# A change to a kernel

A Trainium2 kernel in raw Bass. Each change is traced through the code before it is run; then its result is given, and at the end why.

## The inputs

From the reference program:

~~~python
D_MODEL = 1024
BATCH = 1
SEQ = 256
DEPTH = 2
MLA_HEADS = 8
MLA_NOPE = 64
MLA_ROPE = 32
MLA_V = 64
MLA_Q_RANK = 768
MLA_KV_RANK = 256
DSA_HEADS = 4
DSA_DIM = 64
IDX_HEADS = 8
IDX_DIM = 32
DSA_TOPK_MAX = 256
RET_HEADS = 4
RET_DK = 64
RET_DV = 64
RET_CHUNK = 128
D_FF = 4 * D_MODEL
ROPE_THETA = 10000.0
EPS = 1e-6
Q_BLOCK = 128
MIX_WIDTH = MLA_HEADS * MLA_V + DSA_HEADS * DSA_DIM + RET_HEADS * RET_DV
MLA_COLS = (MLA_Q_RANK, MLA_KV_RANK, MLA_ROPE)
DSA_COLS = (DSA_HEADS * DSA_DIM, DSA_DIM, DSA_DIM, IDX_HEADS * IDX_DIM, IDX_DIM, IDX_HEADS)
RET_COLS = (RET_HEADS * RET_DK, RET_HEADS * RET_DK, RET_HEADS * RET_DV, RET_HEADS * RET_DV)
SPLITS = MLA_COLS + DSA_COLS + RET_COLS
IN_WIDTH = sum(SPLITS)
DEPTH_2 = 1
ATT_PATTERNS = ((128, 1), (512, 4), (2048, 16))
N_ATT_GROUPS = 3
HEADS_PER_GROUP = 4
ATT_HEADS = N_ATT_GROUPS * HEADS_PER_GROUP
HEAD_DIM = 64
ATT_WIDTH = ATT_HEADS * HEAD_DIM
ATT_OUT_WIDTH = HEADS_PER_GROUP * HEAD_DIM
RWKV_HEADS = 8
def setup_inputs(seed=0):
    out = dict(first_inputs(seed))
    for name, value in second_inputs(seed + 1).items():
        if name != "x":
            out[name + "_2"] = value
    return out
def setup_inputs(seed=0):
    import zlib
    import numpy as np
    out = dict(_drawn_inputs(seed))
    spreads = {}
    factors = {'q_norm_gain_2': 3.31,
     'k_norm_gain_2': 5.541,
     'rwkv_ln_b_2': 4.073,
     'b_group_router_2': 56.13,
     'b_expert_router_2': 3.072}
    for name, (base, spread) in spreads.items():
        noise = np.random.default_rng([zlib.crc32(name.encode()), seed]).standard_normal(out[name].shape)
        drawn = base * np.exp(spread * noise) if base else spread * noise
        out[name] = jnp.asarray(drawn.astype(out[name].dtype))
    for name, factor in factors.items():
        out[name] = (out[name] * factor).astype(out[name].dtype)
    return out
~~~

## The kernel

This version passes the check below. Parts that the changes do not touch are left out, as marked.

~~~python
from contextlib import ExitStack
import numpy as np
import concourse.bass as bass
import concourse.mybir as mybir
from concourse.alu_op_type import AluOpType as ALU
F32 = mybir.dt.float32
F32R = mybir.dt.float32r
ACT = mybir.ActivationFunctionType
AX = mybir.AxisListType
def col_blocks(width):
    return [(c, min(512, width - c)) for c in range(0, width, 512)]
P = 128
SEQ, D = 256, 1024
T = SEQ // P
# ... lines 15 to 18 left out
MLA_H, NOPE, ROPE, MLA_V = 8, 64, 32, 64
# ... lines 20 to 26 left out
IN_COLUMNS = (("cq", Q_RANK), ("ckv", KV_RANK), ("kr", ROPE), ("aq", DSA_H * DSA_E), ("ak", DSA_E), ("av", DSA_E), ("qi", IDX_H * IDX_E),
# ... lines 28 to 36 left out
ATT_W = ATT_H * ATT_E
PATTERNS = ((128, 1), (512, 4), (2048, 16))
BUCKETS, REL_MAX = 32, 2048
RW_H, RW_E = 8, 64
RW_W = RW_H * RW_E
LORA_W, LORA_A, LORA_G = 64, 64, 160
C_R, C_K, C_V, C_XW, C_XA, C_XG, RW_IN = np.cumsum([0, RW_W, RW_W, RW_W, LORA_W, LORA_A, LORA_G]).tolist()
GN_EPS = 64e-5
GATE_W = 2 * D
EG, EPG, D_EXP = 4, 8, 512
NE = EG * EPG
# ... lines 48 to 54 stand in the diff
PIECE = 2048
RAWS, SPLITS = 3, 3
PIECE2 = 1024
RAWS2, SPLITS2 = 6, 4
LOW_STEP = 512
IN_BLOCKS = col_blocks(C_CQ) + [(C_CQ + c, w) for c, w in col_blocks(IN_W - C_CQ)]
IN_PARTS = [1 if KD * w <= PIECE else 2 for _, w in IN_BLOCKS]
class Units:
    def __init__(self, full, read_act, read_dve, plan):
        self.full, self.read = full, {"A": read_act, "V": read_dve}
        self.u, last, cnt = {}, {}, {"A": 0, "V": 0}
        for stage, i, bank, eng in plan:
            banks = bank if isinstance(bank, tuple) else (bank,)
# ... lines 68 to 72 left out
class UnitView:
    def __init__(self, units, eng, psum, turn=None):
# ... lines 75 to 81 left out
    def bank(self, key):
        banks = self.U.u[key][1]
        return self.ps[:, banks[0]:banks[-1] + 1, :].rearrange("p b w -> p (b w)")
    def begin(self, key):
        prev = self.U.u[key][4]
        for eng in "AV":
            self._wait_count(eng, max((c for e, c in prev if e == eng), default=0))
        return self.bank(key)
# ... lines 90 to 93 left out
    def finish(self, key, ins):
        self.issued += 1
        assert self.U.u[key][0] == self.issued, (key, self.issued)
        ins.then_inc(self.U.full, 1)
    def wait_full(self, key):
        if self.U.u[key][0] > self.seen["full"]:
            self.seen["full"] = self.U.u[key][0]
            self.e.wait_ge(self.U.full, self.full_count(key))
        return self.bank(key)
    def emptied_by(self, key, ins, eng):
        n, bank, want, idx, _ = self.U.u[key]
        self.emptied[eng] += 1
        assert want == eng and idx == self.emptied[eng], (key, want, eng, idx, self.emptied)
        ins.then_inc(self.U.read[eng], 1)
    def wait_emptied(self, *keys):
        for eng in "AV":
            idx = [self.U.u[key][3] for key in keys if self.U.u[key][2] == eng]
            if idx:
                self._wait_count(eng, max(idx))
# ... lines 113 to 115 left out
        self.u, cnt, last = {}, {"A": 0, "V": 0}, {}
        for key, bank, eng in plan:
# ... lines 118 to 121 left out
        for key, bank, eng in plan:
# ... lines 123 to 131 left out
    def full_at(self, key, ago=0):
        return (self.body + (1 - ago)) * self.U.n + self.U.u[key][0]
    def begin(self, key):
        eng, idx, ago = self.U.u[key][4]
        self.e.wait_ge(self.U.read[eng], (self.body + (1 - ago)) * self.U.cnt[eng] + idx)
        return self.bank(key)
    def finish(self, key, ins):
        ins.then_inc(self.U.full, 1)
    def wait_full(self, key, ago=0):
        self.e.wait_ge(self.U.full, self.full_at(key, ago))
        return self.bank(key)
    def emptied_by(self, key, ins):
        ins.then_inc(self.U.read[self.U.u[key][2]], 1)
    def wait_emptied(self, key, ago=0):
        _, _, eng, idx, _ = self.U.u[key]
        self.e.wait_ge(self.U.read[eng], (self.body + (1 - ago)) * self.U.cnt[eng] + idx)
class Signal:
    def __init__(self, sem, per_turn):
        self.sem, self.per_turn = sem, per_turn
    def wait(self, eng, k, turn=None):
        eng.wait_ge(self.sem, k if turn is None else turn * self.per_turn + k)
class WeightRing:
    def __init__(self, loaded, blocks, first_slot=0):
        self.loaded, self.blocks = loaded, blocks
        self.where, per = {}, [0] * SLOTS
# ... lines 157 to 164 left out
        self.per, self.last = per, held
# ... lines 166 to 187 left out
    def wait_lo(self, eng, j, turn, ago=0):
# ... lines 189 to 207 left out
GROUPS = [(True, t, (h, h + 2)) for t in range(T) for h in range(2)] + \
# ... lines 209 to 221 left out
    plan = interleave("tr1", 4, (0, 1, 2, 3), "V")
# ... lines 223 to 259 left out
CORE = [(t, par) for t in range(T) for par in range(2)]
PROJ_RW, PROJ_QKV, PROJ_GATE = (T * len(b) for b in (RW_BLOCKS, QKV_BLOCKS, GATE_BLOCKS))
def second_plan():
    plan = interleave("tr1", 4, (0, 1, 2, 3), "V")
# ... lines 264 to 271 left out
    for i in range(NA + 2):
        if i < NA:
            plan.append(("S", i, ((0, 1), (2, 3))[i % 2], "A"))
        if 1 <= i <= NA:
            plan.append(("PT", i - 1, (4, 5) if i < NA else (0, 1), "A"))
        if i >= 2:
            plan.append(("O", i - 2, 6 if i <= NA else 4, "V"))
        if i in CUM_AT:
            plan.append(("cum", CUM_AT[i], 7, "V"))
# ... lines 281 to 297 stand in the diff
        plan += [("U", 2 * t + i, 4 * i + 1, "A") for i in range(2)]
        plan += [("yrw", 0, 7, "V")] if t else []
        plan += [] if t else [("yatt", 3, 3, "V")]
# ... lines 301 to 319 left out
def in_columns(w):
    ends = np.cumsum([0] + [n for _, n in IN_COLUMNS])
    at = {name: slice(ends[i], ends[i + 1]) for i, (name, _) in enumerate(IN_COLUMNS)}
# ... lines 323 to 332 left out
def second_columns(name):
    kind, b, i = name
    first_col, blocks = {"qkv": (0, QKV_BLOCKS), "rw": (3 * ATT_W, RW_BLOCKS), "gate": (3 * ATT_W + RW_IN, GATE_BLOCKS)}[kind]
# ... lines 336 to 338 left out
def piece_offsets(pieces, shape):
    at, out = 0, {}
# ... lines 341 to 344 left out
def by_partition(w):
    n, rows, cols = w.shape
    return np.asarray(w).reshape(n, rows // P, P, cols).transpose(0, 2, 1, 3).reshape(n, P, -1)
def second_weights():
    blocks = [(("att_out", 0), ("yatt", 2 * T - 1)), (("rwkv_out", 0), ("yrw", 2 * T - 1))]
# ... lines 350 to 354 left out
TURNS = NE // EPT
# ... lines 356 to 361 left out
    plan = []
# ... lines 363 to 366 left out
def shape_tables():
# ... lines 368 to 381 left out
    before, mid = (i[:, None] <= i[None, :]), (i < P // 2)[:, None]
    c["cum_incl"] = DECAY_RATE * (before.astype(float) - mid)
    c["cum_excl"] = DECAY_RATE * ((i[:, None] < i[None, :]).astype(float) - mid)
    c["halves"] = DECAY_RATE * np.concatenate([mid, ~mid], axis=1)
    c["minus_strict"] = -1.0 * (i[:, None] < i[None, :])
    c["incl"] = 1.0 * before
# ... lines 388 to 396 stand in the diff
                   * np.float32(BUCKETS - exact)).astype(np.int32)
    bucket = np.where(d < exact, np.maximum(d, 0), np.minimum(far, BUCKETS - 1)).astype(int)
    hot = np.zeros((P, 384))
    hot[bucket, np.arange(384)] = 1.0
    c["bucket_hot"] = hot
    for g, (win, dil) in enumerate(PATTERNS):
        hot[BUCKETS + g * HPG:BUCKETS + (g + 1) * HPG] = np.where((d >= 0) & (d <= win) & (d % dil == 0), 0.0, MASKED)
    c["flip"] = np.eye(P)[::-1]
    c["gap"] = np.zeros((P, 126))
    c["places"] = np.tile(np.arange(SLOTS_E), (P, 1))
    c["rank"] = np.tile(np.arange(EPG, 0, -1), (P, 1))
# ... lines 408 to 414 stand in the diff
               ("ln_b", RW_W), ("q_gain", GRP * ATT_E), ("k_gain", GRP * ATT_E), ("g_final", D), ("b_route", EG + NE)):
    ROWS[_n] = (_at, _w)
    _at += _w
def pack(tables, names):
    return np.ascontiguousarray(np.concatenate([tables[n] for n in names], axis=1))
def offsets(tables, names):
    at, out = 0, {}
# ... lines 422 to 425 left out
def program(nc, io, out):
    tables = shape_tables()
    with ExitStack() as ctx:
        def sb(name, words, rows=P):
            return ctx.enter_context(nc.sbuf_tensor(name, [rows, words], F32))
        def sem(name):
            return ctx.enter_context(nc.semaphore(name))
# ... lines 433 to 480 left out
        hTs = sb("hTs", KD * SEQ)
        hT = hTs[:].rearrange("p (k s) -> p k s", k=KD)
        ring = sb("ring", SLOTS * SLOT)
        psum = ctx.enter_context(nc.psum_tensor("psum", [P, 8, 512], F32))
# ... lines 485 to 490 left out
        def second(name):
            o, w = second_at[name]
            return phase_c[:, o:o + w]
        ident, causal = shared("ident"), shared("causal")
        def slot(s, n=SLOT):
            return ring[:, s * SLOT:s * SLOT + n]
        def area(o, n):
            return arena1[:, o:o + n]
# ... lines 499 to 511 left out
        left = area(20112, 256)
# ... lines 513 to 533 left out
        def area(o, n):
            return arena2[:, o:o + n]
# ... lines 536 to 557 left out
        loraT = area(28736, 3 * SEQ).rearrange("p (j s) -> p j s", j=3)
        att = hTs[:, 0:512].rearrange("p (t w) -> p t w", t=T)
# ... lines 560 to 568 stand in the diff
        rw_sq = bufK.rearrange("p t (h e) -> p (t h) e", e=RW_E)
        w_route = area(29248, KD * (EG + NE)).rearrange("p (k n) -> p k n", k=KD)
# ... lines 571 to 585 left out
        zeros, ones = area(17984, P), area(18112, P)
# ... lines 587 to 606 left out
        LW = SplitWeights(layer_pieces(), LU, raw_loaded, sem("weights_hi"), {"P": sem("weights_lo_pool"), "V": sem("weights_lo_dve")},
# ... lines 608 to 655 left out
        qk_ready = sem("qk_ready")
        att_max = sem("att_max")
# ... lines 658 to 664 stand in the diff
        o_ready = sem("o_ready")
        mixed = sem("mixed")
# ... lines 667 to 669 left out
        EU = RoundUnits(sem("moe_unit_full"), sem("moe_emptied_act"), sem("moe_emptied_dve"), moe_plan())
        moe_loaded = [sem(f"moe_loaded{s}") for s in range(MOE_SLOTS)]
        resident_loaded = [sem(f"resident_loaded{j}") for j in range(4)]
        fills_ready = sem("fills_ready")
# ... lines 674 to 677 left out
        last_loaded = [[sem(f"last_loaded{i}_{q_}") for q_ in range(parts - 1)] for i, parts in enumerate(LAST_PARTS)]
# ... lines 679 to 705 left out
        def split_low(W, eng, j, turn):
# ... lines 707 to 709 left out
            step = LOW_STEP if W is LW and eng_name == "P" and W.pieces[j][0][:2] != ("in", 0) else n
# ... lines 711 to 721 left out
        def _(sp):
# ... lines 723 to 779 left out
            for load in loads:
# ... lines 781 to 790 left out
                else:
                    dst, src, s = first_turn[load[0]]
                    sp.dma_start(dst, src).then_inc(moe_loaded[s], 16)
            sp.wait_ge(turns_ready, 1)
            stage_of = lambda s, half: (("gate", half), ("up", half), ("y", half, 1))[s // EPT]
            def next_matrices(first_expert, read, half):
                for dst, src, s in matrices(first_expert):
                    if s % EPT == 0:
                        read.wait_full(stage_of(s, half))
                    sp.dma_start(dst, src).then_inc(moe_loaded[s], 16)
            first = RoundView(EU, sp, psum, 0)
            freed = 0
            for i, parts in enumerate(FIRST_PARTS):
                n = SLOT // parts
                for q_ in range(parts):
# ... lines 806 to 810 left out
                    for dst, src, s in list(matrices(EPT))[EPT * i:EPT * (i + 1)]:
                        arrived = part_loaded[i] if q_ < parts - 1 else moe_loaded[s]
                        sp.dma_start(dst[:, q_ * n:(q_ + 1) * n], src[:, q_ * n:(q_ + 1) * n]).then_inc(arrived, 16)
# ... lines 814 to 822 left out
            for turn in WRITTEN_OUT[:-1]:
                for dst, src, s in matrices(turn * EPT):
# ... lines 825 to 827 left out
                    sp.dma_start(dst, src).then_inc(moe_loaded[s], 16)
            for i, parts in enumerate(LAST_PARTS):
                n = SLOT // parts
                for q_ in range(parts):
                    for dst, src, s in list(matrices((TURNS - 1) * EPT))[EPT * i:EPT * (i + 1)]:
# ... lines 833 to 835 left out
                        sp.dma_start(dst[:, q_ * n:(q_ + 1) * n], src[:, q_ * n:(q_ + 1) * n]).then_inc(arrived, 16)
# ... lines 837 to 846 left out
        def transposes(pe, units, stage, src, js=range(4)):
# ... lines 848 to 860 left out
        def token_major(pe, units, key, lhs, w, ks=None):
# ... lines 862 to 869 left out
        def _(pe):
# ... lines 871 to 902 left out
            with pe.Fori(0, DEPTH) as l:
# ... lines 904 to 949 left out
                def attend_scores(*groups):
                    banks = [masked_bank(g) for g in groups]
                    last = len(GROUPS[groups[0]][2]) - 1
# ... lines 953 to 1041 left out
                for i in range(0, len(RET_UNITS), 2):
                    t, s, _ = RET_UNITS[i]
                    pair = [(i + h0, h0, units.begin(("retS", i + h0))) for h0 in range(2)]
# ... lines 1045 to 1272 left out
            for k in range(2):
                for t in range(T):
                    ins = pe.transpose(bank[:, k * SEQ + t * P:k * SEQ + (t + 1) * P], att[:, t, k * P:(k + 1) * P], ident)
            units.finish(("attT", 0), ins)
            turn_rw(range(6, 8))
            w = weights(("att_out", 0))
            units.wait_emptied(("attT", 0))
# ... lines 1280 to 1337 stand in the diff
                    bank = units.begin(("RHS", 2 * t + i))
                    for c in (2 * i, 2 * i + 1):
                        o = bank[:, c % 2 * P:(c % 2 + 1) * P]
                        if t:
                            pe.matmul(o, rwT[0][:, c, tok], minus_state[:, c, :], start=True, stop=False)
# ... lines 1343 to 1349 left out
                else:
                    project_att(2)
                for i in range(2):
# ... lines 1353 to 1359 stand in the diff
                    units.wait_emptied(("oT", 0))
                    project_rw(0)
                else:
                    project_att(3)
# ... lines 1364 to 1424 left out
            pe.wait_ge(fills_ready, 1)
# ... lines 1426 to 1430 left out
            for i in range(T + 1):
                bank = units.begin(("rank", i))[:, 0:NE]
                left = [ones] * i + [second("incl")] if i < T else [ones] * T
# ... lines 1434 to 1462 left out
            pe.sem_inc(EU.full, EU.n)
            pe.wait_ge(y_zero, 1)
            pe.wait_ge(turns_ready, 1)
            def turn(body, h, at=None):
                units, last = RoundView(EU, pe, psum, body), at == TURNS - 1
# ... lines 1468 to 1522 left out
                banks = [units.begin(("y", h, 0)), units.bank(("y", h, 1))]
# ... lines 1524 to 1555 left out
        def act_transposed(act, units, stage, gain, js):
            for j in js:
                bank = units.wait_full((stage, j))
# ... lines 1559 to 1562 left out
        def dve_transposed(dve, units, stage, gain, js):
            for j in js:
                bank = units.wait_full((stage, j))
# ... lines 1566 to 1569 left out
        def high_transposed(act, units, stage, gain, h, ready, js=range(4)):
            for j in js:
                bank = units.wait_full((stage, j))
# ... lines 1573 to 1577 left out
        def low_transposed(dve, units, stage, nth, gain, h, ready, turn, js=range(4), before=0):
# ... lines 1579 to 1600 left out
        def _(act):
# ... lines 1602 to 1604 left out
            with act.Fori(0, DEPTH) as l:
# ... lines 1606 to 1632 left out
                def exponentials(g):
# ... lines 1634 to 1641 left out
                    act.sem_inc(probs_ready.sem, 1)
# ... lines 1643 to 1712 left out
                for j in range(4):
                    bank = units.wait_full(("mlaT", 4 + j))
                    dst = kTm[0:NOPE, 4 * (j % 2):4 * (j % 2) + 4, j // 2 * P:(j // 2 + 1) * P]
# ... lines 1716 to 1734 left out
                for b in range(FFB + 1):
                    for j in range(2 if b < FFB else 0):
# ... lines 1737 to 1739 left out
                        act.activation(uT[:, 0, b % 2, 2 * j:2 * j + 2, :].rearrange("p f s -> p (f s)"),
                                       hid_sq[i % 4], ACT.Copy).then_inc(hid_hi.sem, 1)
# ... lines 1742 to 1746 left out
            def empty(key, dst, n, func=ACT.Copy, **scale):
                bank = units.wait_full(key)
                units.emptied_by(key, act.activation(dst, bank[:, 0:n], func, **scale), "A")
# ... lines 1750 to 1800 left out
            for j in range(6):
                dst = (qT, kT)[j // 3][:, 2 * (j % 3):2 * (j % 3) + 2, :].rearrange("p c s -> p (c s)")
                empty(("qkT", j), dst, 512)
            act.wait_ge(preproc_done, 1)
            for i in range(NA + 1):
# ... lines 1806 to 1814 left out
                if i < NA:
# ... lines 1816 to 1821 left out
                    act.sem_inc(att_exp, 1)
# ... lines 1823 to 1827 left out
            def empty_rw(j):
                bank = units.wait_full(("rwT", j))
                units.emptied_by(("rwT", j), act.activation(rwT[j % 4][:, :, j // 4 * P:(j // 4 + 1) * P],
                                                            bank.rearrange("p (c s) -> p c s", c=PAIRS), ACT.Copy), "A")
            for j in (0, 2, 4):
                empty_rw(j)
# ... lines 1834 to 1842 stand in the diff
                for i in range(2):
                    empty(("RHS", 2 * t + i), rhs[:, 2 * i:2 * i + 2, :].rearrange("p c e -> p (c e)"), 2 * P)
                if t:
                    empty(("oT", 0), oT[0].rearrange("p k s -> p (k s)"), 512)
# ... lines 1847 to 1854 left out
            act.activation(head_rows(rw_var, 1), head_rows(rw_var, 1), ACT.Sqrt, bias=gn_eps_c, scale=1.0 / RW_E).then_inc(gn_std, 1)
# ... lines 1856 to 1862 left out
            act.activation(rows_high[:, 0, :], x[:, 0, :], ACT.Copy, scale=rstd[:, 0:1]).then_inc(xn2_ready, 1)
# ... lines 1864 to 1866 left out
            act.activation(rows_high[:, 1, :], x[:, 1, :], ACT.Copy, scale=rstd[:, 1:2]).then_inc(xn2_ready, 1)
# ... lines 1868 to 1872 left out
            act.wait_ge(fills_ready, 1)
            act.activation(takeT[:].rearrange("p (t n) -> p t n", t=T), zeros.unsqueeze(1).to_broadcast([P, T, P]), ACT.Copy)
            act.activation(y_parts[:].rearrange("p i (k n) -> p (i k) n", n=P), zeros.unsqueeze(1).to_broadcast([P, 2 * KD, P]),
                           ACT.Copy).then_inc(y_zero, 1)
            act.wait_ge(turns_ready, 1)
            act.sem_inc(EU.read["A"], EU.cnt["A"])
            def high_rows(units, h, ago):
                for c in range(2):
                    bank = units.wait_full(("y", h, c), ago)
                    act.activation(y_parts[:, 0, c * 512:(c + 1) * 512], bank, ACT.Copy, scale=gate_slot).then_inc(y_high, 1)
# ... lines 1883 to 1899 left out
        def rotate(e, x1, x2, cos, sin, tmp):
            shape = x1.shape
# ... lines 1902 to 1913 left out
        def halves(a):
# ... lines 1915 to 1919 left out
        def _(pool):
            pool.sem_inc(LW.lo["P"], len(LW.lo_order["P"]))
            pool.sem_inc(pool_started, 1)
            pool.wait_ge(x_loaded, 16)
            pool.sem_inc(x_done.sem, 2 * T)
            for l in range(DEPTH):
# ... lines 1926 to 1946 left out
                rotate(pool, *halves(heads_of(C_RQ, C_RV, RET_E)), *angles(RET_E), pool_tmp).then_inc(ret_roped.sem, 1)
# ... lines 1948 to 1956 left out
            pool.tensor_tensor(pf[:, :, C_R:C_K].rearrange("p t (h e) -> p t h e", e=RW_E),
                               pf[:, :, C_V:C_XW].rearrange("p t (h e) -> p t h e", e=RW_E),
                               bonus.rearrange("p (t h) -> p t h", t=T).unsqueeze(3).to_broadcast([P, T, RW_H, RW_E]),
                               ALU.mult).then_inc(bonus_v, 1)
# ... lines 1961 to 1974 stand in the diff
            dve.drain()
            dve.memset(eps_c, EPS).then_inc(consts_set, 1)
            dve.sem_inc(LW.lo["V"], len(LW.lo_order["V"]))
# ... lines 1978 to 1981 left out
            dve.tensor_tensor(gains2[:, 2 * KD:3 * KD], gains2[:, 2 * KD:3 * KD], gains2[:, 0:KD], ALU.mult).then_inc(gain_product, 1)
            for l in range(DEPTH):
# ... lines 1984 to 2029 left out
                def negative_max(g):
# ... lines 2031 to 2036 left out
                    dve.tensor_scalar(m, m, -1.0, None, ALU.mult).then_inc(rowmax_ready.sem, 1)
# ... lines 2038 to 2042 left out
                def attend_out(g):
                    dsa, t, heads = GROUPS[g]
                    bank, nh = units.wait_full(("O", g)), len(heads)
                    step = heads[1] - heads[0]
                    dst = (mix_rest if dsa else mix_mla)[:, t, 0:512].rearrange("p (h e) -> p h e", e=MLA_V)
# ... lines 2048 to 2065 left out
                rotate(dve, *halves(heads_of(C_KR, C_AV, ROPE)), *angles(ROPE), dve_tmp).then_inc(kr_roped.sem, 1)
# ... lines 2067 to 2080 left out
                dve.tensor_scalar(rstd[:, 0:T], rstd[:, 0:T], QK ** -0.5, None, ALU.mult).then_inc(rstd_q_ready.sem, 1)
# ... lines 2082 to 2105 left out
                dve.tensor_reduce(ret_var, ret_sq, AX.X, ALU.add).then_inc(ret_var_ready.sem, 1)
# ... lines 2107 to 2111 left out
                rotate(dve, *halves(q[:, :, :, NOPE:QK]), *angles(ROPE), q_tmp).then_inc(q_roped.sem, 1)
# ... lines 2113 to 2118 left out
                dve.tensor_tensor(mix_rest[:, :, 512 - RET_H * RET_E:512],
                                  ret_o.rearrange("p (t h) e -> p t (h e)", t=T), proj[:, :, C_RG:IN_W],
                                  ALU.mult).then_inc(ret_ready.sem, 1)
# ... lines 2122 to 2156 left out
                for b in range(FFB + 1):
                    for j in range(2 if b < FFB else 0):
# ... lines 2159 to 2166 left out
                        dve.sem_inc(hid_sq_ready.sem, 1)
# ... lines 2168 to 2179 left out
                for u in range(2 * T):
# ... lines 2181 to 2184 left out
                    if t == T - 1:
                        dve.drain()
                        dve.sem_inc(x_done.sem, T)
# ... lines 2188 to 2196 left out
            mul, add, sub = ALU.mult, ALU.add, ALU.subtract
# ... lines 2198 to 2217 left out
            dve.sem_inc(bias_done, 1)
# ... lines 2219 to 2235 left out
            dve.tensor_tensor(pf[:, 1, :], pf[:, 1, :], prev[:, 1, :], add).then_inc(pm_ready, 1)
# ... lines 2237 to 2246 left out
            dve.sem_inc(wa_in, 1)
# ... lines 2248 to 2255 left out
            dve.tensor_reduce(th(kk_n), heads(bufK), AX.X, add).then_inc(kk_ss, 1)
# ... lines 2257 to 2298 left out
            dve.tensor_reduce(th(bonus), heads(bufK), AX.X, add).then_inc(bonus_ready, 1)
            dve.drain()
            dve.sem_inc(preproc_done, 1)
            def scale_rw(j):
# ... lines 2303 to 2307 left out
                else:
# ... lines 2309 to 2313 left out
                    dve.sem_inc(scaled, 1)
            for i in range(NA + 2):
                if i < NA:
# ... lines 2317 to 2319 left out
                    dve.tensor_reduce(m, units.wait_full(("S", i))[:, 0:GRP * nk], AX.X, ALU.max)
# ... lines 2321 to 2333 left out
            for j in (1, 3, 5, 7):
                bank = units.wait_full(("rwT", j)).rearrange("p (c s) -> p c s", c=PAIRS)
                units.emptied_by(("rwT", j), dve.tensor_copy(rwT[j % 4][:, :, j // 4 * P:(j // 4 + 1) * P], bank), "V")
            def gate_att(u):
                t, c = u // 2, u % 2
                bank = units.wait_full(("yatt", u))
                g = gates[:, t, c * 512:(c + 1) * 512]
                units.emptied_by(("yatt", u), dve.tensor_tensor(g, bank, g, mul), "V")
            def head_norm(t, step):
                o, sq = rw_o[:, t * RW_H:(t + 1) * RW_H, :], rw_sq[:, t * RW_H:(t + 1) * RW_H, :]
                mean, var, flat = head_rows(rw_mean, t), head_rows(rw_var, t), bufA[:, t, :]
                spread = lambda a: a.unsqueeze(2).to_broadcast([P, RW_H, RW_E])
                dve.drain()
                if step == 0:
                    dve.tensor_reduce(mean, o, AX.X, add)
                    dve.drain()
                    dve.tensor_scalar(mean, mean, 1.0 / RW_E, None, mul)
                elif step == 1:
                    dve.tensor_tensor(o, o, spread(mean), sub)
                    dve.drain()
                    dve.tensor_tensor(sq, o, o, mul)
                elif step == 2:
                    dve.tensor_reduce(var, sq, AX.X, add).then_inc(gn_ss, 1)
                elif step == 3:
                    dve.wait_ge(gn_std, t + 1)
                    dve.reciprocal(var, var)
                    dve.drain()
                    dve.tensor_tensor(o, o, spread(var), mul)
                elif step == 4:
                    dve.tensor_tensor(flat, flat, vec["ln_w"], mul)
                    dve.drain()
                    dve.tensor_tensor(flat, flat, vec["ln_b"], add)
                else:
                    dve.wait_ge(bonus_v, 1)
                    dve.tensor_tensor(flat, flat, r_[:, t, :], add)
                    dve.drain()
                    dve.tensor_tensor(flat, flat, rw_g[:, t, :], mul)
                dve.drain()
            def gate_rw(u):
                t, c = u // 2, u % 2
                bank = units.wait_full(("yrw", u))
                g, a = gates[:, t, D + c * 512:D + (c + 1) * 512], gates[:, t, c * 512:(c + 1) * 512]
# ... lines 2376 to 2412 stand in the diff
                else:
                    gate_att(2)
                    gate_att(3)
                for i in range(2):
                    key = ("OUT", 2 * t + i)
                    bank = units.wait_full(key)[:, 0:4 * RW_E]
                    units.emptied_by(key, dve.tensor_copy(bufA[:, t, 4 * RW_E * i:4 * RW_E * (i + 1)], bank), "V")
                if t == 0:
                    bank = units.wait_full(("state", 0)).rearrange("p (c e) -> p c e", c=PAIRS)
                    dve.wait_ge(sdec_ready, 1)
                    for par in range(2):
                        r = slice(RW_E * par, RW_E * (par + 1))
                        ins = dve.tensor_tensor(state[r, :, RW_E * par:RW_E * (par + 1)], bank[r, :, RW_E * par:RW_E * (par + 1)],
                                                sdec[r].unsqueeze(2).to_broadcast([RW_E, PAIRS, RW_E]), mul)
                    units.emptied_by(("state", 0), ins, "V")
                    dve.drain()
                    dve.tensor_scalar(minus_state, state, -1.0, None, mul).then_inc(state_ready, 1)
# ... lines 2430 to 2436 stand in the diff
                t, c = u // 2, u % 2
                bank = units.wait_full(("wout", u))
                xc = x[:, t, c * 512:(c + 1) * 512]
                units.emptied_by(("wout", u), dve.tensor_tensor(xc, bank, xc, add), "V")
# ... lines 2441 to 2445 left out
            def inverse_root(t):
# ... lines 2447 to 2449 left out
                dve.sem_inc(rstd2_ready, 1)
# ... lines 2451 to 2494 left out
            dve.tensor_tensor(shifted_g, glog, best.unsqueeze(2).to_broadcast([P, T, EG]), sub).then_inc(route_max, 1)
# ... lines 2496 to 2525 left out
            def take_rows(turn):
# ... lines 2527 to 2529 left out
                for t in range(T):
                    for j in range(2 * EPT):
                        at, g = place_now[:, j, t:t + 1], gate_now[:, j, t:t + 1]
# ... lines 2533 to 2550 left out
            dve.sem_inc(turns_ready, 1)
# ... lines 2552 to 2554 left out
            dve.sem_inc(EU.read["V"], EU.cnt["V"] - len(GATHER_BANKS))
# ... lines 2556 to 2589 left out
            def turn(body, h, at=None):
                units, last = RoundView(EU, dve, psum, body), at == TURNS - 1
# ... lines 2592 to 2651 left out
~~~

## The check

Each version is built for the chip and then run in the instruction-level simulator with its race detector on. The run must end, and the outputs must be finite and agree with the reference within bounds. A version can fail by a data race, a semaphore race, a deadlock, NaN or inf, wrong values, a read of memory that it has not written, or a refusal by the build. The simulator fills memory that was never written with NaN and refuses most reads of bytes that still belong to an earlier tile.

## Change 1, to the kernel above

~~~diff
--- before.py
+++ after.py
@@ -48,7 +48,9 @@
 PAIRS = RW_H // 2
 DECAY_RATE = -float(np.exp(-0.5))
 RW_BLOCKS, QKV_BLOCKS, GATE_BLOCKS = col_blocks(RW_IN), col_blocks(3 * ATT_W), col_blocks(GATE_W)
-LEVELS = [2 ** i for i in range(1, 7)]
+LEVELS = [2 ** i for i in range(1, 6)]
+HALF = P // 2
+LATE_INPUTS = ("Mak", "Mrb", "Mrk")
 G_MIX, G_QKV, G_MLP, G_RET, N_GAIN = 0, 8, 16, 24, 26
 SLOT = 4096
 SLOTS = 4
@@ -281,17 +283,18 @@
     rwT = interleave("rwT", 8, (2, 3, 5, 7, 0, 1, 6, 2), "AV")
     plan += rwT[:6] + interleave("attT", 1, (3,), "A") + rwT[6:]
     for t in range(T):
-        for par in range(2):
-            inputs = [(m, 2 * t + par, 4 * par + b, "V") for b, m in enumerate(("NT", "N", "Mak", "Mrb"))] + [("Mrk", 2 * t + par, 4 * par, "V")]
-            if t == 0 and par == 0:
-                inputs = [("yatt", 0, 4, "V")] + inputs[:4] + [("yatt", 1, 5, "V")] + inputs[4:]
-            plan += inputs
+        pair = lambda name, bank, eng, i=None: [(name, 2 * t + par if i is None else (2 * t + par) * 8 + i, 4 * par + bank, eng) for par in range(2)]
+        plan += [] if t else [("yatt", 0, 7, "V")]
+        plan += pair("N", 1, "V") + pair("NT", 0, "V")
+        plan += [] if t else [("yatt", 1, 7, "V")]
         for i in range(len(LEVELS)):
             for par in range(2):
-                plan += [("TT", (2 * t + par) * 8 + i, 4 * par + 3, "A")] if i else []
-                plan.append(("X", (2 * t + par) * 8 + i, 4 * par + 1, "V"))
-            for par in range(2):
-                plan.append(("TX" if i < len(LEVELS) - 1 else "XT", (2 * t + par) * 8 + i, 4 * par + 2, "V"))
+                plan += [("X", (2 * t + par) * 8 + i, 4 * par + 3, "V"), ("TT", (2 * t + par) * 8 + i, 4 * par + 2, "A")]
+            plan += pair(LATE_INPUTS[i], 0, "V") if i < len(LATE_INPUTS) else []
+            plan += pair("T", 1, "V", i)
+        for par in range(2):
+            plan += [("XF", 2 * t + par, 4 * par + 3, "V"), ("TT", (2 * t + par) * 8 + len(LEVELS), 4 * par + 2, "A")]
+        plan += pair("XT", 0, "V")
         plan += [("RHS", 2 * t + i, 4 * i, "A") for i in range(2)]
         plan += [] if t else [("yatt", 2, 7, "V")]
         plan += [("oT", 0, 3, "A")] if t else []
@@ -388,9 +391,9 @@
     def level(m):
         r, k = i[:, None], i[None, :]
         return (r // (2 * m) == k // (2 * m)) & (r // m % 2 == 1) & (k // m % 2 == 0)
-    c["minus_level1"] = -1.0 * level(1)
-    c["level1T"] = 1.0 * level(1).T
-    c["levels"] = np.concatenate([level(m) for m in LEVELS], axis=1)
+    own = lambda m: np.where(i[:, None] < HALF, m[:, 0:HALF], m[:, HALF:P])
+    c["minus_level1"] = np.concatenate([-1.0 * own(level(1)), own(np.eye(P))], axis=1)
+    c["levels"] = np.concatenate([own(level(m)) for m in LEVELS] + [np.zeros((P, 7 * P - len(LEVELS) * HALF))], axis=1)
     d = np.float32(255) - np.arange(384, dtype=np.float32)
     exact = BUCKETS // 2
     far = exact + (np.log(np.maximum(d, 1) / np.float32(exact)) / np.float32(np.log(REL_MAX / exact))
@@ -408,7 +411,7 @@
     return {k: np.ascontiguousarray(v, dtype=np.float32) for k, v in c.items()}
 SHARED = ("ident", "causal")
 FIRST = ("cos32", "sin32", "cos64", "sin64", "decay")
-SECOND = ("cum_incl", "cum_excl", "halves", "minus_strict", "minus_level1", "level1T", "levels",
+SECOND = ("cum_incl", "cum_excl", "halves", "minus_strict", "minus_level1", "levels",
           "bucket_hot", "flip", "gap", "incl", "places", "rank")
 ROWS, _at = {}, 0
 for _n, _w in (("mu", RW_IN), ("w0", RW_W), ("a0", RW_W), ("k_k", RW_W), ("k_a", RW_W), ("r_k", RW_W), ("ln_w", RW_W),
@@ -560,9 +563,10 @@
         attT = hTs[:, 512:1024].rearrange("p (k s) -> p k s", k=2)
         oT = [area(o, 512).rearrange("p (k s) -> p k s", k=4) for o in (28736, 0)]
         rwT = [area(1024 * j, 1024).rearrange("p (c s) -> p c s", c=PAIRS) for j in range(4)]
-        core = [{n: area(21056 + 3584 * par + 512 * j, 512).rearrange("p (c s) -> p c s", c=PAIRS)
-                 for j, n in enumerate(("NT", "T", "TT", "X", "Mak", "Mrb", "Mrk"))} for par in range(2)]
-        rhs = core[0]["X"]
+        core = [{n: area(21056 + 3584 * par + 512 * j, PAIRS * w).rearrange("p (c s) -> p c s", c=PAIRS)
+                 for j, (n, w) in enumerate((("NT", P), ("T", HALF), ("TT", HALF), ("X", HALF), ("Mak", P), ("Mrb", P), ("Mrk", P)))}
+                for par in range(2)]
+        rhs = area(21056 + 1536, 512).rearrange("p (c s) -> p c s", c=PAIRS)
         rw_u = area(28224, RW_W).rearrange("p (h e) -> p h e", h=RW_H)
         state, minus_state = (hTs[:, 1024 + 512 * j:1536 + 512 * j].rearrange("p (c n) -> p c n", c=PAIRS) for j in range(2))
         rw_o = bufA.rearrange("p t (h e) -> p (t h) e", e=RW_E)
@@ -658,7 +662,6 @@
         att_exp = sem("att_exp")
         cum_exp, sdec_ready = sem("cum_exp"), sem("sdec_ready")
         scaled = sem("scaled")
-        core_masked = sem("core_masked")
         core_start = sem("core_start")
         state_ready = sem("state_ready")
         gn_ss, gn_std = sem("gn_ss"), sem("gn_std")
@@ -1280,58 +1283,90 @@
             def project_att(u):
                 t, c = u // 2, u % 2
                 token_major(pe, units, ("yatt", u), lambda k: attT[:, k, t * P:(t + 1) * P], w[:, :, c * 512:(c + 1) * 512])
-            def core_inputs(t, par, names):
-                r, n, tok = slice(RW_E * par, RW_E * (par + 1)), 2 * t + par, slice(t * P, (t + 1) * P)
-                A, B, K, Rr = (rwT[j][r] for j in range(4))
-                of = {"NT": (B, A), "N": (A, B), "Mak": (K, A), "Mrb": (B, Rr), "Mrk": (K, Rr)}
-                for name in names:
-                    left_m, right_m = of[name]
-                    bank = units.begin((name, n))
-                    for c in range(PAIRS):
-                        ins = pe.matmul(bank[:, c * P:(c + 1) * P], left_m[:, c, tok], right_m[:, c, tok], start=True, stop=True)
-                    units.finish((name, n), ins)
+            def core_inputs(t, name):
+                tok = slice(t * P, (t + 1) * P)
+                A, B, K, Rr = rwT
+                left_m, right_m = {"NT": (B, A), "Mak": (K, A), "Mrb": (B, Rr), "Mrk": (K, Rr)}[name]
+                banks = [units.begin((name, 2 * t + par)) for par in range(2)]
+                for c in range(PAIRS):
+                    for par in range(2):
+                        r = slice(RW_E * par, RW_E * (par + 1))
+                        ins = pe.matmul(banks[par][:, c * P:(c + 1) * P], left_m[r, c, tok], right_m[r, c, tok], start=True, stop=True)
+                        if c == PAIRS - 1:
+                            units.finish((name, 2 * t + par), ins)
+            blocks = [slice(HALF * b, HALF * (b + 1)) for b in range(2)]
+            at = lambda c: slice(c * HALF, (c + 1) * HALF)
+            def core_diagonals(t):
+                A, B = rwT[0:2]
+                banks = [units.begin(("N", 2 * t + par)) for par in range(2)]
+                for c in range(PAIRS):
+                    for b, rows in enumerate(blocks):
+                        tok = slice(t * P + HALF * b, t * P + HALF * (b + 1))
+                        for par in range(2):
+                            r = slice(RW_E * par, RW_E * (par + 1))
+                            ins = pe.matmul(banks[par][rows, at(c)], A[r, c, tok], B[r, c, tok], start=True, stop=True)
+                            if c == PAIRS - 1 and b == 1:
+                                units.finish(("N", 2 * t + par), ins)
+            def by_blocks(bank, left, right):
+                for c in range(PAIRS):
+                    for rows in blocks:
+                        ins = pe.matmul(bank[rows, at(c)], left(rows, c), right(rows, c), start=True, stop=True)
+                return ins
             for t in range(T):
                 tok = slice(t * P, (t + 1) * P)
-                for par in range(2):
-                    if t == 0 and par == 0:
-                        project_att(0)
-                        units.wait_emptied(*(("rwT", j) for j in range(8)))
-                    core_inputs(t, par, ("NT", "N", "Mak", "Mrb"))
-                    if t == 0 and par == 0:
-                        project_att(1)
-                    core_inputs(t, par, ("Mrk",))
-                last = len(LEVELS) - 1
+                if t == 0:
+                    project_att(0)
+                    units.wait_emptied(*(("rwT", j) for j in range(8)))
+                core_diagonals(t)
+                core_inputs(t, "NT")
+                if t == 0:
+                    project_att(1)
+                def turned_inverse(n, i, m):
+                    bank = units.begin(("TT", 8 * n + i))
+                    units.finish(("TT", 8 * n + i), by_blocks(bank, lambda rows, c: m["T"][rows, c, :], lambda rows, c: ident[rows, rows]))
+                def inverse_ready(n, i):
+                    if i:
+                        units.wait_emptied(("T", 8 * n + i - 1))
+                    else:
+                        pe.wait_ge(core_start, n + 1)
                 for i in range(len(LEVELS)):
                     for par in range(2):
                         n, m = 2 * t + par, core[par]
-                        if i == 0:
-                            pe.wait_ge(core_start, n + 1)
-                        else:
-                            units.wait_emptied(("TX", 8 * n + i - 1))
-                            bank = units.begin(("TT", 8 * n + i))
-                            for c in range(PAIRS):
-                                ins = pe.transpose(bank[:, c * P:(c + 1) * P], m["T"][:, c, :], ident)
-                            units.finish(("TT", 8 * n + i), ins)
+                        inverse_ready(n, i)
+                        units.wait_emptied(("NT", n))
                         bank = units.begin(("X", 8 * n + i))
-                        for c in range(PAIRS):
-                            ins = pe.matmul(bank[:, c * P:(c + 1) * P], m["NT"][:, c, :], m["T"][:, c, :], start=True, stop=True)
-                        units.finish(("X", 8 * n + i), ins)
+                        units.finish(("X", 8 * n + i), by_blocks(bank, lambda rows, c: m["NT"][rows, c, rows], lambda rows, c: m["T"][rows, c, :]))
+                        turned_inverse(n, i, m)
+                    if i < len(LATE_INPUTS):
+                        core_inputs(t, LATE_INPUTS[i])
                     for par in range(2):
                         n, m = 2 * t + par, core[par]
-                        units.wait_emptied(("X", 8 * n + i), *([("TT", 8 * n + i)] if i else []))
-                        key, left_m, right_m = (("TX", 8 * n + i), "TT", "X") if i < last else (("XT", 8 * n + i), "X", "TT")
-                        bank = units.begin(key)
-                        for c in range(PAIRS):
-                            ins = pe.matmul(bank[:, c * P:(c + 1) * P], m[left_m][:, c, :], m[right_m][:, c, :], start=True, stop=True)
-                        units.finish(key, ins)
+                        units.wait_emptied(("X", 8 * n + i), ("TT", 8 * n + i))
+                        bank = units.begin(("T", 8 * n + i))
+                        units.finish(("T", 8 * n + i), by_blocks(bank, lambda rows, c: m["TT"][rows, c, :], lambda rows, c: m["X"][rows, c, :]))
+                upper, lower = blocks
+                for par in range(2):
+                    n, m = 2 * t + par, core[par]
+                    inverse_ready(n, len(LEVELS))
+                    bank = units.begin(("XF", n))
+                    for c in range(PAIRS):
+                        ins = pe.matmul(bank[lower, at(c)], m["NT"][upper, c, lower], m["T"][upper, c, :], start=True, stop=True)
+                    units.finish(("XF", n), ins)
+                    turned_inverse(n, len(LEVELS), m)
+                for par in range(2):
+                    n, m = 2 * t + par, core[par]
+                    units.wait_emptied(("XF", n), ("TT", 8 * n + len(LEVELS)))
+                    bank = units.begin(("XT", n))
+                    for c in range(PAIRS):
+                        ins = pe.matmul(bank[upper, at(c)], m["X"][lower, c, :], m["NT"][lower, c, lower], start=True, stop=True)
+                    units.finish(("XT", n), ins)
                 def value(c, par):
                     h = 2 * c + par
                     return pf[:, t, C_V + h * RW_E:C_V + (h + 1) * RW_E]
                 def project_rw(u):
                     token_major(pe, units, ("yrw", u), lambda k: oT[u // 2][:, k, :],
                                 weights(("rwkv_out", 0))[:, :, u % 2 * 512:(u % 2 + 1) * 512])
-                units.wait_emptied(*((m, 2 * t + par) for m in ("Mak", "Mrb", "Mrk") for par in range(2)),
-                                   *(("XT", 8 * (2 * t + par) + len(LEVELS) - 1) for par in range(2)))
+                units.wait_emptied(*((m, 2 * t + par) for m in ("Mak", "Mrb", "Mrk", "XT") for par in range(2)))
                 if t:
                     pe.wait_ge(state_ready, 1)
                 for i in range(2):
@@ -1353,7 +1388,7 @@
                     units.wait_emptied(("RHS", 2 * t + i))
                     bank = units.begin(("U", 2 * t + i))
                     for h in range(4 * i, 4 * i + 4):
-                        ins = pe.matmul(bank[:, h % 4 * RW_E:(h % 4 + 1) * RW_E], core[h % 2]["TT"][:, h // 2, :],
+                        ins = pe.matmul(bank[:, h % 4 * RW_E:(h % 4 + 1) * RW_E], core[h % 2]["NT"][:, h // 2, :],
                                         rhs[:, h // 2, h % 2 * RW_E:(h % 2 + 1) * RW_E], start=True, stop=True)
                     units.finish(("U", 2 * t + i), ins)
                 if t:
@@ -1834,9 +1869,17 @@
             empty(("attT", 0), hTs[:, 512:1024], 512)
             empty_rw(6)
             for t in range(T):
-                for i in range(1, len(LEVELS)):
+                for i in range(len(LEVELS) + 1):
                     for par in range(2):
-                        empty(("TT", 8 * (2 * t + par) + i), core[par]["TT"].rearrange("p c s -> p (c s)"), 512)
+                        key, m = ("TT", 8 * (2 * t + par) + i), core[par]
+                        if i < len(LEVELS):
+                            empty(key, m["TT"].rearrange("p c s -> p (c s)"), PAIRS * HALF)
+                        else:
+                            bank = units.wait_full(key)[:, 0:PAIRS * HALF].rearrange("p (c s) -> p c s", c=PAIRS)
+                            for b in range(2):
+                                rows = slice(HALF * b, HALF * (b + 1))
+                                ins = act.activation(m["NT"][rows, :, rows], bank[rows], ACT.Copy)
+                            units.emptied_by(key, ins, "A")
                     if t == 1 and i == 3:
                         act.wait_ge(gn_ss, 1)
                         act.activation(head_rows(rw_var, 0), head_rows(rw_var, 0), ACT.Sqrt, bias=gn_eps_c, scale=1.0 / RW_E).then_inc(gn_std, 1)
@@ -1961,14 +2004,6 @@
             pool.memset(state, 0.0)
             pool.memset(zeros, 0.0)
             pool.memset(ones, 1.0).then_inc(fills_ready, 1)
-            eye = ident.unsqueeze(1).to_broadcast([P, PAIRS, P])
-            for n, (t, par) in enumerate(CORE):
-                m = core[par]
-                pool.wait_ge(core_masked, n + 1)
-                pool.tensor_tensor(m["TT"], m["NT"], second("level1T").unsqueeze(1).to_broadcast([P, PAIRS, P]), ALU.mult)
-                pool.tensor_tensor(m["T"], m["T"], eye, ALU.add)
-                pool.drain()
-                pool.tensor_tensor(m["TT"], m["TT"], eye, ALU.add).then_inc(core_start, 1)
         @block.vector
         def _(dve):
             dve.memset(stat[:], 1.0)
@@ -2376,37 +2411,47 @@
                 units.emptied_by(("yrw", u), dve.tensor_tensor(g, bank, g, mul), "V")
                 dve.drain()
                 dve.tensor_tensor(a, a, g, add).then_inc(mixed, 1)
-            every = lambda name: second(name).unsqueeze(1).to_broadcast([P, PAIRS, P])
+            every = lambda table: table.unsqueeze(1).to_broadcast([P, PAIRS, table.shape[1]])
+            over_pairs = lambda bank, w: bank[:, 0:PAIRS * w].rearrange("p (c s) -> p c s", c=PAIRS)
+            def masked_inputs(t, name):
+                for par in range(2):
+                    bank = over_pairs(units.wait_full((name, 2 * t + par)), P)
+                    mask = second("minus_strict" if name in ("NT", "Mak") else "incl")
+                    units.emptied_by((name, 2 * t + par), dve.tensor_tensor(core[par][name], bank, every(mask), mul), "V")
             for t in range(T):
+                if t == 0:
+                    gate_att(0)
                 for par in range(2):
-                    n, m = 2 * t + par, core[par]
-                    four = lambda key: units.wait_full(key).rearrange("p (c s) -> p c s", c=PAIRS)
-                    if n == 0:
-                        gate_att(0)
-                    for name, dst, mask in (("NT", "NT", "minus_strict"), ("N", "T", "minus_level1"), ("Mak", "Mak", "minus_strict"),
-                                            ("Mrb", "Mrb", "incl"), ("Mrk", "Mrk", "incl")):
-                        bank = four((name, n))
-                        units.emptied_by((name, n), dve.tensor_tensor(m[dst], bank, every(mask), mul), "V")
-                        if n == 0 and name == "Mrb":
-                            gate_att(1)
-                        if name == "N":
-                            dve.drain()
-                            dve.sem_inc(core_masked, 1)
+                    bank = over_pairs(units.wait_full(("N", 2 * t + par)), HALF)
+                    units.emptied_by(("N", 2 * t + par), dve.tensor_tensor(core[par]["T"], bank, every(second("minus_level1")[:, 0:HALF]), mul), "V")
+                dve.drain()
+                for par in range(2):
+                    dve.tensor_tensor(core[par]["T"], core[par]["T"], every(second("minus_level1")[:, HALF:P]), add).then_inc(core_start, 1)
+                masked_inputs(t, "NT")
+                if t == 0:
+                    gate_att(1)
                 for i in range(len(LEVELS)):
-                    level = second("levels")[:, i * P:(i + 1) * P].unsqueeze(1).to_broadcast([P, PAIRS, P])
+                    level = second("levels")[:, i * HALF:(i + 1) * HALF]
                     for par in range(2):
                         key = ("X", 8 * (2 * t + par) + i)
-                        bank = units.wait_full(key).rearrange("p (c s) -> p c s", c=PAIRS)
-                        units.emptied_by(key, dve.tensor_tensor(core[par]["X"], bank, level, mul), "V")
+                        bank = over_pairs(units.wait_full(key), HALF)
+                        units.emptied_by(key, dve.tensor_tensor(core[par]["X"], bank, every(level), mul), "V")
+                    if i < len(LATE_INPUTS):
+                        masked_inputs(t, LATE_INPUTS[i])
                     for par in range(2):
-                        stage, name = ("TX", "T") if i < len(LEVELS) - 1 else ("XT", "TT")
-                        key, a = (stage, 8 * (2 * t + par) + i), core[par][name]
-                        bank = units.wait_full(key).rearrange("p (c s) -> p c s", c=PAIRS)
-                        if stage == "XT":
-                            units.wait_emptied(("TT", key[1]))
-                        units.emptied_by(key, dve.tensor_tensor(a, bank, a, add), "V")
+                        key, a = ("T", 8 * (2 * t + par) + i), core[par]["T"]
+                        units.emptied_by(key, dve.tensor_tensor(a, over_pairs(units.wait_full(key), HALF), a, add), "V")
                     if t == 1:
                         head_norm(0, i)
+                upper, lower = slice(0, HALF), slice(HALF, P)
+                for par in range(2):
+                    bank = over_pairs(units.wait_full(("XF", 2 * t + par)), HALF)
+                    units.emptied_by(("XF", 2 * t + par), dve.tensor_copy(core[par]["X"][lower], bank[lower]), "V")
+                for par in range(2):
+                    bank = over_pairs(units.wait_full(("XT", 2 * t + par)), HALF)
+                    units.emptied_by(("XT", 2 * t + par), dve.tensor_copy(core[par]["NT"][upper, :, lower], bank[upper]), "V")
+                if t == 1:
+                    head_norm(0, len(LEVELS))
                 if t:
                     dve.sem_inc(o_ready, 1)
                     gate_rw(0)
@@ -2430,7 +2475,7 @@
             for step in range(3):
                 head_norm(1, step)
             gate_rw(1)
-            for step in range(3, len(LEVELS)):
+            for step in range(3, len(LEVELS) + 1):
                 head_norm(1, step)
             dve.sem_inc(o_ready, 1)
             def add_out2(u):
~~~

### Trace

1. Hunks in order.
- Constants: `LEVELS` becomes 2..32 (five entries); `HALF` = 64 and `LATE_INPUTS` are new.
- Plan: new order and banks for yatt 0/1, N, NT, X, TT, Mak/Mrb/Mrk, T, XF, XT.
- Tables: `minus_level1` is now [64 mask | 64 eye], `levels` is 64 wide per level and padded, `level1T` is gone.
- Buffers: T, TT and X take 64 columns per pair; `rhs` gets its own area expression.
- Semaphore `core_masked` is removed.
- PE: diagonal-block products, then a final off-diagonal step; U reads NT.
- ACT: six TT empties, the last one into NT. Pool: the core loop is removed. DVE: masks, T start, XF/XT copies, head_norm to `len(LEVELS) + 1`.

2. Does the issue order match the plan, which `finish` asserts? For t=0 the plan gives yatt0, N0, N1, NT0, NT1, yatt1. PE runs `project_att(0)`, `core_diagonals` (finish at c=3, b=1 for par 0, then par 1), `core_inputs(t, "NT")`, `project_att(1)`. At i=0 the plan has X0, TT0, X8, TT8, Mak0, Mak1, T0, T8, and PE issues exactly these. At i=2 the late pair is Mrk; at i=4 there is none. The tail is XF0, TT5, XF1, TT13, XT0, XT1, as coded. The orders agree.

3. The emptying order is asserted per engine. For V: yatt0, N, N, NT, NT, yatt1, then X, X, late, late, T, T per level, then XF, XF, XT, XT. DVE's code follows that line by line. For A: TT by level and par, i=0..5, then RHS. ACT's `for i in range(len(LEVELS) + 1)` gives the same.

4. Do bank waits form a cycle? yatt0 takes bank 7, last held by rwT 3, which DVE empties before `gate_att(0)`. yatt1 waits for yatt0, emptied first in DVE's loop. X of par 1 takes bank 7 after yatt1, and DVE runs `gate_att(1)` before its first X. Late inputs in 0/4 follow NT; T in 1/5 follows N; XT in 0/4 follows Mrk; RHS follows XT. Each predecessor is emptied by an earlier instruction of its engine. No cycle arises here.

5. Which waits went with the removed Pool loop? Pool waited on `core_masked` and incremented `core_start`. Now DVE does `dve.drain()`, then two adds, each `.then_inc(core_start, 1)`. The count is 1, 2 at t=0 and 3, 4 at t=1; PE waits n+1 = 1, 2, 3, 4. Only DVE increments it. The drain orders the in-place add after the mask multiply. `fills_ready` keeps its increment on the `ones` memset.

6. Is the table area unchanged? Before: 128 + 128 + 6·128 = 1024 words. After: 128 + 320 + (896 − 320) = 1024 words. Later tables keep their offsets, and `level1T` has no remaining printed reader. `every` takes its width from `table.shape[1]`, 64 for each half and 128 for the strict masks.

7. Is the algebra right? `matmul` gives lhsT.T @ rhs, as the Trainium skill's TensorE page states. NT holds −b·a masked strictly upper, so NT.T is the negative strict lower matrix N. T starts as identity plus the level-1 part of N. At a level, X = N_bb T_bb masked by `own(level(m))`, TT is T.T through `ident[rows, rows]`, and the T product is T X, added to T. Levels 1, 2, 4, 8, 16, 32 complete each 64-block.

8. Off-diagonal step: XF = `NT[upper, c, lower]`.T @ `T[upper]` = N21 T11 on the lower partitions. XT = `X[lower]`.T @ `NT[lower, c, lower]`. The second operand must be T22.T by then: ACT copies TT level 5 into `m["NT"][rows, :, rows]`, and PE waits for `("TT", 8 * n + len(LEVELS))`. So XT = (T22 N21 T11).T, copied to `NT[upper, :, lower]`. `NT[lower, :, upper]` remains zero from the strict mask. NT is then the full transposed inverse, and U's lhsT is correct.

9. Does ACT overwrite NT diagonals still being read? The last diagonal readers are the X products of level 4. ACT waits for TT level 5, issued later on PE; the TensorE page says matmuls start and complete in program order. XF reads only the upper/lower block, disjoint from ACT's bytes, and it finishes before that TT anyway. DVE writes that block only after XT full. The ACT increment rides on the second copy; the first copy's block is next read by U, and U waits for RHS, which ACT empties later on its strict FIFO. The order holds.

10. Other reuse. DVE's T update at level i follows PE's X and TT reads, since it waits for T full. Its read of the prior T is ordered through PE, which waited for T of level i−1 emptied before X. X at level i+1 is written after X full, behind the level-i T product. `rhs` starts at 22592, the same words as `core[0]["X"]`; ACT writes it after RHS full, which follows XT, the last reader of X. At t=1 X is rewritten behind U on PE. TT at offset 1024 is first written by ACT after a PE product that waited on DVE's core start. These close.

11. Are all bytes read also written? N, X, TT and T write both row halves and 256 columns, and readers take `PAIRS * HALF` = 256. XF writes only lower partitions and `bank[lower]` is read; XT only upper and `bank[upper]` is read. `X[lower]` spans 256 columns, all copied. No unwritten read appears.

12. Are half-array matmuls safe in one bank? `by_blocks` alternates row tile 0 into PSUM partitions 0–63 and row tile 64 into 64–127 of one bank. The PSUM page quotes the vendor that different row tiles may not access one bank at once, yet its measured TensorE collision is for the same bank × quadrant, and zero regions are per quadrant. These outputs use quadrants 0–1 and 2–3, with different column tiles. In `core_diagonals` and `core_inputs` the two row tiles go to separate banks. Each product starts its own group and nothing accumulates, so clearing bits harms nothing. The vendor sentence stays a residual risk: no printed line orders the two halves.

13. Operand legality: lhsT and rhs share start partitions 0 or 64, and outputs start at 0 or 64. DVE and ACT copies start input and output on the same half, and the T add has both SBUF inputs starting at partition 0.

14. head_norm with five levels: at t=1 steps 0..4 run at i=0..4 and step 5 follows the XT copies; the tail runs 0–2 and 3–5. ACT waits `gn_ss` after TT level 3; DVE posts it after level 2's T. DVE step 3 waits `gn_std`, which ACT posts without needing anything later from DVE. No deadlock there. `o_ready` follows step 5 and its drain.

15. Weighing: no certain fault was met. The riskiest access is `by_blocks` writing one bank from two row tiles, closed by `bank[rows, at(c)]` keeping them in different quadrants. Second is ACT's write into NT, closed by the wait on TT level 5. Left-out parts (loads keyed on stages, the `OUT` lines) cannot be traced. The forecast is a pass.

Verdict before the run: it passes the check (chance of passing: 83 in 100).

### Result

The version failed with a data race.

~~~text
RaceCondition: Single-core race (core 0)
WRITE(hTs) without proper synchronization with prior op WRITE(hTs) which is Pool instruction #289, but this WRITE is only synchronized with Pool instructions through #287.
Prior Instruction I-8431 :  PL Memset out=[dt.float32@hTs_set+1024:[[2048, 128], [1, 512]]] mode=Const constant=0 
Current Instruction I-9863 : DVE TensorTensor wait:S[sdec_ready]>=1 out=[dt.float32@hTs_set+1024:[[2048, 64], [128, 4], [1, 64]]] in=[dt.float32@psum_set+1536:[[4096, 64], [128, 4], [1, 64]], dt.float32@stat2_set+112:[[224, 64], [1, 4], [0, 64]]] op=AluOpType.mult 
  Fil
~~~

## Trying a fix

The message sets Pool instruction #289, the memset of 512 words at hTs+1024, which is `pool.memset(state, 0.0)`, against the DVE multiply that writes 64 partitions of `state` after `sdec_ready`. DVE is ordered only behind Pool #287. The message is cut at "Fil". Before the change Pool ran that memset first and then its core loop, whose `core_start` PE awaited; DVE awaited PE's later units, so the order reached it by that chain. The change moved the `core_start` increments to DVE, and `fills_ready` is awaited in print only by PE and ACT, after the core. A late memset could erase the new state. A repair must put Pool's fill before DVE's first write of `state`. `fills_ready` already rides on the last fill. A wait beside `sdec_ready` also covers the read for `minus_state` and, through `state_ready`, PE's reads. `zeros` and `ones` keep their own printed waits.

~~~diff
--- before.py
+++ after.py
@@ -2466,4 +2466,5 @@
                     bank = units.wait_full(("state", 0)).rearrange("p (c e) -> p c e", c=PAIRS)
                     dve.wait_ge(sdec_ready, 1)
+                    dve.wait_ge(fills_ready, 1)
                     for par in range(2):
                         r = slice(RW_E * par, RW_E * (par + 1))
~~~

The increment on the `ones` memset follows the `state` memset on Pool's queue, so a count of 1 covers #289. ACT already trusts that order for `zeros`. The semaphore rises once, no count changes, and Pool's printed fills wait for nothing from the core, so no deadlock is expected. The remaining risk is another order lost with the Pool loop in left-out lines, or the half-array writes of `by_blocks` to one bank; both seem smaller than the chance of a pass. Chance of passing: 84 in 100.

The patched version passed the check.

The run confirms that one wait on `fills_ready` before DVE's write of `state` clears the reported race; the patched version was not run on a chip. The patch cures the fault and keeps every part of the change. It gives up only the freedom of that DVE write to run ahead of Pool's later fills of `zeros` and `ones`, which the wait covers too.

## Why change 1 failed

The Trainium skill's architecture page gives the deciding rule: the engines are independent, and unsynchronized access to the same memory is a real hazard. Before the change the protection was Pool's queue order from the memsets to its `core_start` increment, which reached DVE through PE. The patch's signal, `fills_ready`, rests on the same queue order, since each Q7 core finishes its share of one instruction before the next. On a chip a late memset could wipe the state.

The trace in hindsight. Step 5 went wrong. It asked which waits left with the Pool loop, matched the `core_start` counts, and closed with "`fills_ready` keeps its increment on the `ones` memset." It assumed that the removed handshake served only T and TT, and it never asked whether DVE waits for `fills_ready`.

The diff's context shows `pool.memset(state, 0.0)` just before the removed loop. Following the new signaller of `core_start` back would have shown that it no longer comes after Pool's memsets.

Step 10, "Other reuse", listed T, X, `rhs` and TT but did not visit `state`. Step 15 consequently ranked two other accesses as the riskiest and found no fault. The PSUM question in step 12 was not what the message reports, and the patched version passed the check with those writes as they stood.

To carry over. When a change moves a semaphore's increments from one engine to another, list every earlier read and write on the old engine that the semaphore also ordered through its queue. For each later access that conflicts with one of them, find a wait, direct or through other engines, that still reaches that engine.
